# Setup staging of the adaLN weights, pacing of the output-weight preparation, and removal of unused DRAM copies of the V weight chunks

A Trainium2 kernel in Tile, reviewed for correctness before it was run.

## The reference

~~~python
import jax, jax.numpy as jnp
from jax import lax
import numpy as np
D_MODEL = 1024
BATCH = 1
SEQ = 4096
DEPTH = 1
HEAD_DIM = 64
SB_HEADS = 8
SW_HEADS = 8
SW_KV_HEADS = 2
SB_WIDTH = SB_HEADS * HEAD_DIM
SW_WIDTH = SW_HEADS * HEAD_DIM
SW_KV_WIDTH = SW_KV_HEADS * HEAD_DIM
MIX_WIDTH = SB_WIDTH + SW_WIDTH
WINDOW = 128
BLOCK = 128
RMS_EPS = 1e-6
NEG_INF = -1e30
IN_SPLIT_SIZES = (SB_WIDTH, SB_WIDTH, SB_WIDTH, SB_WIDTH, SW_WIDTH, SW_KV_WIDTH, SW_KV_WIDTH, SW_WIDTH)
IN_WIDTH = 4 * SB_WIDTH + 2 * SW_WIDTH + 2 * SW_KV_WIDTH
kernel_name = "hymba_stickbreak_swa_sink_adaln"
def rmsnorm(x, g):
    xf = x.astype(jnp.float32)
    y = xf * lax.rsqrt(jnp.mean(xf * xf, axis=-1, keepdims=True) + RMS_EPS)
    return (y * g.astype(jnp.float32)).astype(x.dtype)
def alibi_slopes(n):
    return jnp.asarray([2.0 ** (-8.0 * (h + 1) / n) for h in range(n)], dtype=jnp.float32)
def stick_breaking_attention(q, k, v):
    S, Dh = q.shape[1], q.shape[3]
    scale = Dh ** -0.5
    outs = []
    for start in range(0, S, BLOCK):
        end = start + BLOCK
        qb = q[:, start:end]
        kb = k[:, :end]
        vb = v[:, :end]
        z = jnp.einsum('bqhd,bkhd->bhqk', qb, kb).astype(jnp.float32) * scale
        qpos = start + jnp.arange(BLOCK)[:, None]
        kpos = jnp.arange(end)[None, :]
        causal = kpos < qpos
        log_beta = jax.nn.log_sigmoid(z)
        log_1mb = jnp.where(causal, jax.nn.log_sigmoid(-z), 0.0)
        later = lax.cumsum(log_1mb, axis=3, reverse=True) - log_1mb
        w = jnp.where(causal, jnp.exp(log_beta + later), 0.0)
        outs.append(jnp.einsum('bhqk,bkhd->bqhd', w.astype(v.dtype), vb))
    return jnp.concatenate(outs, axis=1)
def sliding_window_sink_attention(q, k, v, sinks, slopes):
    B, S, H, Dh = q.shape
    Hkv = k.shape[2]
    G = H // Hkv
    nb = S // BLOCK
    qb = q.reshape(B, nb, BLOCK, Hkv, G, Dh)
    def band(t):
        tb = t.reshape(B, nb, BLOCK, Hkv, Dh)
        prev = jnp.pad(tb[:, :-1], ((0, 0), (1, 0), (0, 0), (0, 0), (0, 0)))
        return jnp.concatenate([prev, tb], axis=2)
    kb, vb = band(k), band(v)
    s = jnp.einsum('bnqhgd,bnshd->bhgnqs', qb, kb).astype(jnp.float32) * (Dh ** -0.5)
    r = jnp.arange(BLOCK)[:, None]
    j = jnp.arange(2 * BLOCK)[None, :]
    rel = (BLOCK + r - j)
    kpos = (jnp.arange(nb)[:, None, None] - 1) * BLOCK + j[None]
    valid = (rel >= 0)[None] & (rel < WINDOW)[None] & (kpos >= 0)
    m = slopes.reshape(Hkv, G)[:, :, None, None, None]
    logits = s - m * rel.astype(jnp.float32)
    logits = jnp.where(valid, logits, NEG_INF)
    sink = jnp.broadcast_to(sinks.astype(jnp.float32).reshape(1, Hkv, G, 1, 1, 1),
                            logits.shape[:-1] + (1,))
    p = jax.nn.softmax(jnp.concatenate([logits, sink], axis=-1), axis=-1)[..., :-1]
    o = jnp.einsum('bhgnqs,bnshd->bnqhgd', p.astype(v.dtype), vb)
    return o.reshape(B, S, H, Dh)
def setup_inputs(seed: int = 0) -> dict:
    key = jax.random.key(seed)
    ks = jax.random.split(key, 11)
    D = D_MODEL
    x = jax.random.normal(ks[0], (BATCH, SEQ, D), jnp.float32)
    c = jax.random.normal(ks[1], (BATCH, D), jnp.float32)
    w_ada = jax.random.normal(ks[2], (DEPTH, D, 3 * D), jnp.float32) * (0.5 * D ** -0.5)
    b_ada = jax.random.normal(ks[3], (DEPTH, 3 * D), jnp.float32) * 0.01
    norm_g = 1.0 + 0.01 * jax.random.normal(ks[4], (DEPTH, D), jnp.float32)
    w_in = jax.random.normal(ks[5], (DEPTH, D, IN_WIDTH), jnp.float32) * (D ** -0.5)
    sinks = jax.random.normal(ks[6], (DEPTH, SW_HEADS), jnp.float32) * 0.5
    w_out = jax.random.normal(ks[7], (DEPTH, MIX_WIDTH, D), jnp.float32) * (MIX_WIDTH ** -0.5)
    final_g = 1.0 + 0.01 * jax.random.normal(ks[8], (D,), jnp.float32)
    return {"x": x, "c": c, "w_ada": w_ada, "b_ada": b_ada, "norm_g": norm_g,
            "w_in": w_in, "sinks": sinks, "w_out": w_out, "final_g": final_g}
def reference(x, c, w_ada, b_ada, norm_g, w_in, sinks, w_out, final_g):
    B, S, _ = x.shape
    slopes = alibi_slopes(SW_HEADS)
    offsets = np.cumsum(IN_SPLIT_SIZES)[:-1].tolist()
    cond = jax.nn.silu(c)
    for l in range(DEPTH):
        mod = cond @ w_ada[l] + b_ada[l]
        shift, scale, gate = jnp.split(mod, 3, axis=-1)
        h = rmsnorm(x, norm_g[l]) * (1.0 + scale[:, None, :]) + shift[:, None, :]
        proj = h @ w_in[l]
        sb_q, sb_k, sb_v, sb_g, sw_q, sw_k, sw_v, sw_g = jnp.split(proj, offsets, axis=-1)
        y_sb = stick_breaking_attention(
            sb_q.reshape(B, S, SB_HEADS, HEAD_DIM),
            sb_k.reshape(B, S, SB_HEADS, HEAD_DIM),
            sb_v.reshape(B, S, SB_HEADS, HEAD_DIM)).reshape(B, S, SB_WIDTH)
        y_sb = y_sb * jax.nn.silu(sb_g)
        y_sw = sliding_window_sink_attention(
            sw_q.reshape(B, S, SW_HEADS, HEAD_DIM),
            sw_k.reshape(B, S, SW_KV_HEADS, HEAD_DIM),
            sw_v.reshape(B, S, SW_KV_HEADS, HEAD_DIM),
            sinks[l], slopes).reshape(B, S, SW_WIDTH)
        y_sw = y_sw * jax.nn.silu(sw_g)
        y = jnp.concatenate([y_sb, y_sw], axis=-1) @ w_out[l]
        x = x + gate[:, None, :] * y
    return rmsnorm(x, final_g)
_drawn_inputs = setup_inputs
def setup_inputs(seed=0):
    import zlib
    import numpy as np
    out = dict(_drawn_inputs(seed))
    spreads = {}
    factors = {'b_ada': 8.0, 'norm_g': 8.0, 'sinks': 200.0, 'final_g': 200.0}
    for name, (base, spread) in spreads.items():
        noise = np.random.default_rng([zlib.crc32(name.encode()), seed]).standard_normal(out[name].shape)
        drawn = base * np.exp(spread * noise) if base else spread * noise
        out[name] = __import__('jax').numpy.asarray(drawn.astype(out[name].dtype))
    for name, factor in factors.items():
        out[name] = (out[name] * factor).astype(out[name].dtype)
    return out
~~~

## The kernel before

This version gave wrong values:

~~~text
output 0 (1, 4096, 1024): relative error 1.067e+00 (under 2e-2 is asked for); farthest at (0, 3203, 504): -1713.406494140625 for 790.6810913085938
~~~

Parts that the change does not touch are left out, as marked.

~~~python
from contextlib import ExitStack
import concourse.bass as bass
import concourse.tile as tile
from concourse import mybir
from concourse._compat import with_exitstack
F32 = mybir.dt.float32
F16 = mybir.dt.float16
BF16 = mybir.dt.bfloat16
I32 = mybir.dt.int32
AF = mybir.ActivationFunctionType
ALU = mybir.AluOpType
PSUM = bass.MemoryType.PSUM
DRAM = bass.MemoryType.DRAM
D = 1024
KD = D // 128
NCH = 26
SBQ, SBK, SBV, SBG, SWQ, SWK, SWV, SWG = 0, 4, 8, 12, 16, 20, 21, 22
T = 512
NB = T // 128
EPS = 1e-6
HS = 16.0
WS = 1024.0
PROJ = 1.0 / (HS * WS)
YS = 1.0 / 16.0
OUTS = 1.0 / (YS * WS)
NEG = -1e30
TICK = 5200.0
LAG, LAG2 = 7000.0, 2000.0
PASSES = ((0, 0), (0, 1), (1, 0))
class Kern:
    def __init__(self, tc, x, c, w_ada, b_ada, norm_g, w_in, sinks, w_out, final_g, out):
        self.tc, self.nc = tc, tc.nc
        self.x, self.c, self.w_ada, self.b_ada, self.norm_g = x[0], c, w_ada[0], b_ada, norm_g
        self.w_in, self.sinks, self.w_out, self.final_g, self.out = w_in[0], sinks, w_out[0], final_g, out[0]
        self.S = self.x.shape[0]
        self.NS = self.S // T
        self.general = False
    def open_const(self, ctx):
        tc, nc = self.tc, self.nc
        p = ctx.enter_context(tc.tile_pool(name="const", bufs=1))
        self.const = p
        d = ctx.enter_context(tc.tile_pool(name="dram", bufs=1, space=DRAM))
        self.wsc = [d.tile([128, KD, 2, 128], F16, name=f"wsc{i}") for i in range(NCH)]
        self.ident = p.tile([128, 128], F32, name="ident")
        self.wo = p.tile([128, KD, 2, D], F16, name="wo")
        self.wv = p.tile([128, KD, 2, 640], F16, name="wv")
        self.bias = p.tile([128, 256], BF16, name="bias")
        self.d1 = p.tile([128, 4, 256], BF16, name="d1")
        self.ones = p.tile([128, 1], F32, name="ones")
        self.fg = p.tile([128, D], F32, name="fg")
        self.a16 = p.tile([128, KD], F32, name="a16")
        self.s16 = p.tile([128, KD], F32, name="s16")
        self.sink = p.tile([128, 8], F32, name="sink")
        self.nsink = p.tile([128, 8], F32, name="nsink")
        self.mh = p.tile([128, 1], F32, name="mh")
        self.alive = p.tile([128, 4], F32, name="alive")
    def open_work(self, ctx, sfx, bufs):
        self.P = {}
        for nm, n in bufs.items():
            kw = dict(space=PSUM) if nm in ("mm", "z", "pv") else {}
            self.P[nm] = ctx.enter_context(self.tc.tile_pool(name=nm + sfx, bufs=n, **kw))
    def f32t(self):
        return self.P["f"].tile([128, D], F32, tag="f", name="f")
    def mm(self):
        return self.P["mm"].tile([128, 512], F32, tag="mm", name="mm")
    def setup_small(self):
        nc = self.nc
        P = self.P
        rows = P["f"].tile([40, 128], F32, tag="f", name="rows")
        nc.sync.dma_start(out=rows[0:8, :], in_=self.c.rearrange("o (k p) -> (o k) p", p=128))
        nc.sync.dma_start(out=rows[8:16, :], in_=self.norm_g.rearrange("o (k p) -> (o k) p", p=128))
        nc.sync.dma_start(out=rows[16:40, :], in_=self.b_ada.rearrange("o (k p) -> (o k) p", p=128))
        nc.gpsimd.memset(self.ident, 0.0)
        nc.gpsimd.affine_select(out=self.ident, in_=self.ident, pattern=[[-1, 128]],
                                compare_op=ALU.not_equal, fill=1.0, base=0, channel_multiplier=1)
        nc.vector.memset(self.mh, -0.5)
        nc.vector.memset(self.ones, 1.0)
        nc.vector.memset(self.alive, 0.0)
        ps = self.mm()
        nc.tensor.transpose(ps[:, 0:40], rows[:, :], self.ident[0:40, 0:40])
        col = self.const.tile([128, 40], F32, name="col")
        nc.vector.tensor_copy(col, ps[:, 0:40])
        cond = self.const.tile([128, KD], F32, name="cond")
        nc.scalar.activation(cond, col[:, 0:8], AF.Sigmoid)
        nc.vector.tensor_tensor(out=cond, in0=cond, in1=col[:, 0:8], op=ALU.mult)
        self.col, self.cond = col, cond
    def mod_part(self, which, k, st):
        nc = self.nc
        acc = self.fg
        ck = self.cond[:, k:k + 1]
        if k == 0:
            nc.vector.tensor_scalar(out=acc, in0=st, scalar1=ck, scalar2=None, op0=ALU.mult)
        else:
            nc.vector.scalar_tensor_tensor(out=acc, in0=st, scalar=ck, in1=acc, op0=ALU.mult, op1=ALU.add)
    def mod_load(self, which, k, st):
        self.nc.sync.dma_start(out=st, in_=self.w_ada[k * 128:(k + 1) * 128, which * D:(which + 1) * D])
    def mod_cols(self, which):
        nc = self.nc
        ps = self.P["pv"].tile([128, 512], F32, tag="pv", name="modps")
        for j in range(KD):
            nc.tensor.matmul(out=ps[:, j:j + 1], lhsT=self.fg[:, j * 128:(j + 1) * 128], rhs=self.ones[:, 0:1],
                             start=True, stop=True)
        mod = self.const.tile([128, KD], F32, name=f"mod{which}")
        o = 16 + which * KD
        nc.vector.tensor_tensor(out=mod, in0=ps[:, 0:KD], in1=self.col[:, o:o + KD], op=ALU.add)
        return mod
    def setup_x0(self):
        nc = self.nc
        stage = self.wo.rearrange("p m e n -> p m (e n)").bitcast(F32)
        xs = [self.x_load(self.x[b * 128:(b + 1) * 128, :]) for b in range(2)]
        for k in range(KD):
            self.mod_load(1, k, stage[:, k])
        xs += [self.x_load(self.x[b * 128:(b + 1) * 128, :]) for b in range(2, NB)]
        for k in range(KD):
            self.mod_load(0, k, stage[:, k])
        xT = self.P["hT"].tile([128, KD, T], F32, tag="hT", name="xT")
        for t in xs[:2]:
            self.x_norm(t)
        for k in range(KD):
            self.mod_part(1, k, stage[:, k])
        for t in xs[2:]:
            self.x_norm(t)
        scale = self.mod_cols(1)
        nc.vector.tensor_scalar(out=self.a16, in0=scale, scalar1=1.0, scalar2=HS, op0=ALU.add, op1=ALU.mult)
        nc.vector.tensor_tensor(out=self.a16, in0=self.a16, in1=self.col[:, 8:16], op=ALU.mult)
        for k in range(KD):
            ps = self.mm()
            for b in range(NB):
                nc.tensor.transpose(ps[:, b * 128:(b + 1) * 128], xs[b][:, k * 128:(k + 1) * 128], self.ident)
            nc.scalar.activation(xT[:, k, :], ps, AF.Identity, scale=self.a16[:, k:k + 1])
        self.stage_load()
        self.stage_load()
        self.stage_load()
        for k in range(KD):
            self.mod_part(0, k, stage[:, k])
        shift = self.mod_cols(0)
        self.stage_split()
        nc.vector.tensor_scalar(out=self.s16, in0=shift, scalar1=HS, scalar2=None, op0=ALU.mult)
        self.spare = xT
        hT = self.hT[0] = self.P["hT"].tile([128, KD, 2, T], F16, tag="hT", name="hT")
        for k in range(KD):
            nc.scalar.activation(hT[:, k, 0, :], xT[:, k, :], AF.Identity, bias=self.s16[:, k:k + 1])
            nc.vector.scalar_tensor_tensor(out=hT[:, k, 1, :], in0=xT[:, k, :], scalar=self.s16[:, k:k + 1],
                                           in1=hT[:, k, 0, :], op0=ALU.add, op1=ALU.subtract)
    def setup_masks(self):
        nc = self.nc
        nc.sync.dma_start(out=self.sink, in_=self.sinks.to_broadcast([128, 8]))
        nc.vector.tensor_scalar(out=self.nsink, in0=self.sink, scalar1=-1.0, scalar2=None, op0=ALU.mult)
        rel = self.P["y32"].tile([128, 256], F32, tag="y32", name="rel")
        nc.gpsimd.iota(rel, pattern=[[-1, 256]], base=128, channel_multiplier=1,
                       allow_small_or_imprecise_dtypes=True)
        nc.vector.tensor_scalar(out=self.bias, in0=rel, scalar1=-1.0, scalar2=None, op0=ALU.mult)
        nc.gpsimd.affine_select(out=self.bias, in_=self.bias, pattern=[[-1, 256]], compare_op=ALU.is_ge,
                                fill=NEG, base=128, channel_multiplier=1)
        nc.gpsimd.affine_select(out=self.bias, in_=self.bias, pattern=[[1, 256]], compare_op=ALU.is_ge,
                                fill=NEG, base=-1, channel_multiplier=-1)
        nc.gpsimd.memset(self.d1, 1.0)
        nc.gpsimd.affine_select(out=self.d1, in_=self.d1, pattern=[[0, 4], [1, 256]], compare_op=ALU.is_ge,
                                fill=0.0, base=-128, channel_multiplier=-1)
    def setup_wo_items(self):
        nc = self.nc
        st = {}
        def load(i):
            if i >= 2 * KD:
                return
            t = st[i] = self.spare.rearrange("p (a b) t -> p a (b t)", b=2)[:, i % 4, :]
            if i < KD:
                self.mod_load(2, i, t)
            else:
                nc.sync.dma_start(out=t, in_=self.w_out[(i - KD) * 128:(i - KD + 1) * 128, :])
        def gates(i):
            self.mod_part(2, i, st.pop(i))
            if i == KD - 1:
                gb = st["gb"] = self.fg
                for k in range(KD):
                    sl = gb[:, k * 128:(k + 1) * 128]
                    nc.vector.scalar_tensor_tensor(out=sl, in0=self.ident, scalar=self.col[:, 32 + k:33 + k], in1=sl,
                                                   op0=ALU.mult, op1=ALU.add)
                ones = self.f32t()[:, 0:128]
                nc.vector.memset(ones, 1.0)
                pss = [self.mm(), self.mm()]
                for n in range(2):
                    nc.tensor.matmul(out=pss[n], lhsT=ones, rhs=gb[:, n * 512:(n + 1) * 512], start=True, stop=True)
                for n in range(2):
                    nc.vector.tensor_scalar(out=gb[:, n * 512:(n + 1) * 512], in0=pss[n], scalar1=WS, scalar2=None,
                                            op0=ALU.mult)
        def wo(i):
            t = st.pop(i)
            m = i - KD
            nc.gpsimd.tensor_tensor(out=t, in0=t, in1=st["gb"], op=ALU.mult)
            nc.scalar.activation(self.wo[:, m, 0, :], t, AF.Copy)
            nc.gpsimd.tensor_tensor(out=self.wo[:, m, 1, :], in0=t, in1=self.wo[:, m, 0, :], op=ALU.subtract)
        def first():
            load(0)
            load(1)
        def step(i):
            load(i + 2)
            gates(i) if i < KD else wo(i)
        return [(0.0, first)] + [(0.0, lambda i=i: step(i)) for i in range(2 * KD)] + [(0.0, self.load_fg)]
    def stage_load(self):
        if self.spos[0] < len(self.sorder):
            c = self.sorder[self.spos[0]]
            self.spos[0] += 1
            st = self.f32t().rearrange("p (k n) -> p k n", n=128)
            self.nc.sync.dma_start(out=st, in_=self.w_in[:, c * 128:(c + 1) * 128].rearrange("(k p) n -> p k n", p=128))
            self.staged.append(st)
    def stage_split(self):
        nc = self.nc
        if self.spos[1] >= self.spos[0]:
            return
        c = self.sorder[self.spos[1]]
        self.spos[1] += 1
        st = self.staged.pop(0)
        if SBV <= c < SBV + 4:
            dst = self.wv[:, :, :, (c - SBV) * 128:(c - SBV + 1) * 128]
        elif c == SWV:
            dst = self.wv[:, :, :, 512:640]
        else:
            dst = self.wq[(0, c)] = self.P["w"].tile([128, KD, 2, 128], F16, tag="w", name="w")
        nc.scalar.activation(dst[:, :, 0, :], st, AF.Copy, scale=WS)
        nc.vector.scalar_tensor_tensor(out=dst[:, :, 1, :], in0=st, scalar=WS, in1=dst[:, :, 0, :],
                                       op0=ALU.mult, op1=ALU.subtract)
        nc.sync.dma_start(out=self.wsc[c][:], in_=dst)
    def w_prefetch(self, s, c):
        t = self.wq[(s, c)] = self.P["w"].tile([128, KD, 2, 128], F16, tag="w", name="w")
        self.nc.sync.dma_start(out=t, in_=self.wsc[c][:])
    def load_fg(self):
        self.nc.sync.dma_start(out=self.fg, in_=self.final_g.unsqueeze(0).to_broadcast([128, D]))
    def rinv(self, ssq):
        nc = self.nc
        r = self.P["sm"].tile([128, 1], F32, tag="r", name="r")
        nc.gpsimd.tensor_scalar(out=r, in0=ssq, scalar1=1.0 / D, scalar2=EPS, op0=ALU.mult, op1=ALU.add)
        nc.gpsimd.tensor_tensor(out=r, in0=r, in1=self.mh, op=ALU.pow)
        return r
    def x_load(self, src):
        xt = self.f32t()
        self.nc.sync.dma_start(out=xt, in_=src)
        return xt
    def ssq(self, xt):
        junk = self.P["h32"].tile([128, D], BF16, tag="h32", name="junk")
        ssq = self.P["sm"].tile([128, 1], F32, tag="ssq", name="ssq")
        self.nc.scalar.activation(junk, xt, AF.Square, accum_out=ssq)
        return self.rinv(ssq)
    def x_norm(self, xt):
        r = self.ssq(xt)
        self.nc.vector.tensor_scalar(out=xt, in0=xt, scalar1=r, scalar2=None, op0=ALU.mult)
    def x_items(self, s, row0):
        nc = self.nc
        st = {}
        def load(g):
            for b in (2 * g, 2 * g + 1):
                st[b] = self.x_load(self.x[bass.ds(row0 + b * 128, 128), :])
        def norm(g):
            for b in (2 * g, 2 * g + 1):
                self.x_norm(st[b])
        def tr(g, k):
            if g == 0 and k == 0:
                self.hT[s] = self.P["hT"].tile([128, KD, 2, T], F16, tag="hT", name="hT")
            hT = self.hT[s]
            ps = self.mm()
            for j in range(2):
                for i in range(2):
                    kk = k + j
                    nc.tensor.transpose(ps[:, j * 256 + i * 128: j * 256 + (i + 1) * 128],
                                        st[2 * g + i][:, kk * 128:(kk + 1) * 128], self.ident)
            h = self.P["h32"].tile([128, 2, 256], F32, tag="h32", name="h32")
            for j in range(2):
                kk = k + j
                nc.scalar.activation(h[:, j, :], ps[:, j * 256:(j + 1) * 256], AF.Identity,
                                     bias=self.s16[:, kk:kk + 1], scale=self.a16[:, kk:kk + 1])
            cols = slice(g * 256, (g + 1) * 256)
            nc.vector.tensor_copy(hT[:, k:k + 2, 0, cols], h)
            nc.gpsimd.tensor_tensor(out=hT[:, k:k + 2, 1, cols], in0=h, in1=hT[:, k:k + 2, 0, cols], op=ALU.subtract)
        out = []
        for g in range(2):
            out.append(([(0.0, lambda g=g: load(g))], [(0.0, lambda g=g: norm(g))],
                        [(440.0, lambda g=g, k=k: tr(g, k)) for k in range(0, KD, 2)]))
        return out
    def chunk_items(self, s, c, evac):
# ... lines 280 to 282 left out
        def part(k0):
            if k0 == 0:
                st["ps"] = self.mm()
                self.advance_w(s)
            elif k0 == 4 and s == 0 and self.spos[1] < 11:
                self.advance_w(s)
            w, hT, ps = self.wq[(s, c)], self.hT[s], st["ps"]
            for k in range(k0, k0 + 2):
                for i, (a, b) in enumerate(PASSES):
                    nc.tensor.matmul(out=ps, lhsT=w[:, k, a, :], rhs=hT[:, k, b, :],
                                     start=(k == 0 and i == 0), stop=(k == KD - 1 and i == 2))
            if k0 == KD - 2:
                evac(ps)
# ... lines 296 to 298 left out
        return items
    def split_heads(self, ps, dst, scale=(PROJ, PROJ)):
        nc = self.nc
        a, b = scale
        nc.scalar.activation(dst[0:64, 0], ps[0:64], AF.Copy, scale=a)
        nc.scalar.activation(dst[64:128, 1], ps[64:128], AF.Copy, scale=b)
        nc.vector.scalar_tensor_tensor(out=dst[64:128, 0], in0=ps[0:64], scalar=a, in1=dst[0:64, 0],
                                       op0=ALU.mult, op1=ALU.subtract)
        nc.vector.scalar_tensor_tensor(out=dst[0:64, 1], in0=ps[64:128], scalar=b, in1=dst[64:128, 1],
                                       op0=ALU.mult, op1=ALU.subtract)
    def evac_q(self, s, pair):
        def f(ps):
            nc = self.nc
            t = self.P["q"].tile([128, 2, 2, T], F16, tag="q", name="q")
            h = 2 * (pair - 4)
            self.split_heads(ps, t[:, 0], (PROJ, PROJ) if pair < 4 else (PROJ * 2.0 ** (h - 2), PROJ * 2.0 ** (h - 1)))
            nc.sync.dma_start(out=t[0:64, 1], in_=t[64:128, 0])
            nc.sync.dma_start(out=t[64:128, 1], in_=t[0:64, 0])
            self.q[(s, pair)] = t
        return f
    def evac_k(self, s, pair, pool):
        def f(ps):
            t = self.P[pool].tile([128, 2, T], F16, tag=pool, name=pool)
# ... lines 322 to 324 left out
    def evac_g(self, s, pair):
        def f(ps):
            nc = self.nc
            t = self.P["gs"].tile([128, T], F32, tag="gs", name="gs")
# ... lines 329 to 332 left out
    def v_items(self, s, blk0):
        nc = self.nc
        st = {}
        def evac(ps, tb, cols):
            if tb not in st:
                st[tb] = self.v[blk0 + tb] = self.P["v"].tile([128, 2, 640], F16, tag="v", name="v")
# ... lines 339 to 344 left out
        def part(tb, k0):
# ... lines 346 to 348 left out
            for k in range(k0, k0 + 2):
                for i, (b, a) in enumerate(PASSES):
                    nc.tensor.matmul(out=ps, lhsT=hT[:, k, b, tb * 128:(tb + 1) * 128], rhs=self.wv[:, k, a, 0:512],
                                     start=(k == 0 and i == 0), stop=(k == KD - 1 and i == 2))
            if k0 == KD - 2:
                evac(ps, tb, slice(0, 512))
        def shared(tb):
# ... lines 356 to 359 left out
            for k in range(KD):
                for i, (b, a) in enumerate(PASSES):
                    nc.tensor.matmul(out=ps, lhsT=hT[:, k, b, tb * 128:(tb + 1) * 128], rhs=self.wv[:, k, a, 512:640],
                                     start=(k == 0 and i == 0), stop=(k == KD - 1 and i == 2))
            if tb == NB - 1:
                for b in range(NB):
# ... lines 366 to 371 left out
    def att_s1(self, s, pair, g, st):
        nc = self.nc
        P = self.P
# ... lines 375 to 378 left out
        z = P["z"].tile([128, 4, 256], F32, tag="z", name="z")
        for h in range(2):
            kh = (pair - 4) // 2 if sw else h
            for i in range(2):
# ... lines 383 to 392 left out
                else:
                    for j in range(2):
                        nc.tensor.matmul(out=o, lhsT=q[:, j, h, cols], rhs=kt[:, kh, (qb - 1) * 128:(qb + 1) * 128],
                                         start=(j == 0), stop=(j == 1))
        if g == 0 and (not sw or pair == 7):
            nc.sync.dma_start(out=kp, in_=kt[:, :, T - 128:T])
        if not sw:
            nb = P["nb"].tile([128, 4, 256], F32, tag="nb", name="nb")
            be = P["beta"].tile([128, 4, 256], F32, tag="beta", name="beta")
            nc.scalar.activation(nb, z, AF.Sigmoid, scale=-0.125)
            nc.scalar.activation(be, z, AF.Sigmoid, scale=0.125)
            nc.gpsimd.affine_select(out=be[:, :, 128:256], in_=be[:, :, 128:256], pattern=[[0, 4], [-1, 128]],
                                    compare_op=ALU.is_ge, fill=0.0, base=-1, channel_multiplier=1)
            d1 = self.d1.rearrange("p u n -> p (u n)")[:, ::-1]
            nbf = nb.rearrange("p u n -> p (u n)")[:, ::-1]
# ... lines 408 to 415 left out
        else:
            sp = P["nb"].tile([128, 4, 256], F32, tag="nb", name="sp")
            p = P["beta"].tile([128, 4, 256], F32, tag="beta", name="p")
            nm = P["sm"].tile([128, 4], F32, tag="nm", name="nm")
            sm = P["sm"].tile([128, 4], F32, tag="smm", name="smm")
            es = P["sm"].tile([128, 4], F32, tag="es", name="es")
            h0 = (pair - 4) * 2
            first = (s == 0 and g == 0 and not self.general)
            for u in range(4):
                h = h0 + u // 2
                c0 = 128 if (first and u % 2 == 0) else 0
                bias = self.bias0 if (self.general and g == 0 and u % 2 == 0) else self.bias
                nc.vector.tensor_tensor_reduce(out=sp[:, u, c0:256], in0=z[:, u, c0:256], in1=bias[:, c0:256],
                                               scale=-2.0 ** -(h + 1), scalar=self.nsink[:, h:h + 1], op0=ALU.add, op1=ALU.min,
                                               accum_out=nm[:, u:u + 1])
            for u in range(4):
                c0 = 128 if (first and u % 2 == 0) else 0
                if c0:
                    nc.gpsimd.memset(p[:, u, 0:128], 0.0)
# ... lines 435 to 447 left out
    def split_w(self, st):
        nc = self.nc
        w = st["w32"]
        t = st["w"] = self.P["w16"].tile([128, 2, D], F16, tag="w16", name="w16")
        nc.scalar.activation(t[:, 0], w, AF.Copy, scale=WS)
        nc.vector.scalar_tensor_tensor(out=t[:, 1], in0=w, scalar=WS, in1=t[:, 0], op0=ALU.mult, op1=ALU.subtract)
    def att_s2(self, st):
        wT = st["wT"] = self.P["wT"].tile([128, 2, KD, 128], F16, tag="wT", name="wT")
        for e in range(2):
            self.nc.sync.dma_start_transpose(out=wT[:, e], in_=st["w"][:, e, :])
    def att_s3(self, s, pair, g, st, blk0):
        nc = self.nc
        sw = pair >= 4
        wT = st["wT"].rearrange("p e (h c) n -> p e h (c n)", h=2)
        pv = self.P["pv"].tile([128, 256], F32, tag="pv", name="pv")
        b = blk0 + 2 * g
        for n, (vb, c0, c1, o0) in enumerate(((b, 128, 384, 0), (b - 1, 0, 128, 0), (b + 1, 384, 512, 128))):
            v = self.v[vb]
            for i, (a, e) in enumerate(PASSES):
                for h in range(2):
                    vc = 512 + (pair - 4) // 2 * 64 if sw else pair * 128 + h * 64
                    nc.tensor.matmul(out=pv[h * 64:(h + 1) * 64, o0:o0 + c1 - c0], lhsT=v[:, a, vc:vc + 64],
                                     rhs=wT[:, e, h, c0:c1], start=(n == 0 and i == 0), stop=(n == 2 and i == 2),
                                     skip_group_check=True)
        cols = slice(g * 256, (g + 1) * 256)
        if self.general and not sw:
            nc.vector.tensor_copy(self.acc[:, pair, cols], pv)
            return
        self.gate(s, pair, g, pv)
    def gate(self, s, pair, g, pv):
        nc = self.nc
        if g == 0:
            self.yT[(s, pair)] = self.P["yT"].tile([128, 2, T], F16, tag="yT", name="yT")
        y = self.yT[(s, pair)]
        cols = slice(g * 256, (g + 1) * 256)
        y32 = self.P["y32"].tile([128, 256], F32, tag="y32", name="y32")
# ... lines 484 to 486 left out
    def o_items(self, s, tb, row0):
# ... lines 488 to 491 left out
        def part(n, m0):
            if n == 0 and m0 == 0:
                st["x"] = self.f32t()
                nc.sync.dma_start(out=st["x"], in_=self.x[rows, :])
            if m0 == 0:
                st["ps"] = self.mm()
            ps = st["ps"]
            for m in range(m0, m0 + 2):
                y = self.yT[(s, m)]
                for i, (a, b) in enumerate(PASSES):
                    nc.tensor.matmul(out=ps, lhsT=y[:, a, tb * 128:(tb + 1) * 128],
                                     rhs=self.wo[:, m, b, n * 512:(n + 1) * 512],
                                     start=(m == 0 and i == 0), stop=(m == 7 and i == 2))
            if m0 == 6:
                xt = st["x"]
                sl = slice(n * 512, (n + 1) * 512)
                nc.vector.scalar_tensor_tensor(out=xt[:, sl], in0=ps, scalar=OUTS, in1=xt[:, sl],
                                               op0=ALU.mult, op1=ALU.add)
                if n == 1:
                    r = self.ssq(xt)
                    nc.vector.scalar_tensor_tensor(out=xt, in0=xt, scalar=r, in1=self.fg, op0=ALU.mult, op1=ALU.mult)
                    nc.sync.dma_start(out=self.out[rows, :], in_=xt)
        for n in range(2):
            for m0 in range(0, 8, 2):
                items.append((1300.0, lambda n=n, m0=m0: part(n, m0)))
        return items
    def advance_w(self, s):
        if s == 0 and self.spos[1] < len(self.sorder):
            self.stage_load()
            self.stage_split()
        elif s != "G" and self.wpos < len(self.worder):
            self.w_prefetch(*self.worder[self.wpos])
            self.wpos += 1
    def main(self):
        nc = self.nc
        NS = self.NS
        self.hT, self.q, self.k, self.g, self.v, self.yT, self.wq = {}, {}, {}, {}, {}, {}, {}
        self.kp = [self.P["kp"].tile([128, 2, 128], F16, name=f"kp{i}") for i in range(5)]
        order = [SWK] + [SWG + p for p in range(4)] + [SWQ + p for p in range(4)]
        for p in range(4):
            order += [SBK + p, SBQ + p, SBG + p]
        self.worder = [(s, c) for s in range(1, NS) for c in order]
        self.sorder = [SWK, SWG, SWG + 1, SWG + 2, SBV, SWG + 3, SBV + 1, SWQ, SBV + 2, SBV + 3, SWV] + order[6:]
        self.spos, self.staged = [0, 0], []
        self.wpos = 0
        self.vready = {-1}
        self.setup_small()
        self.setup_masks()
        for i in range(5):
            nc.gpsimd.memset(self.kp[i], 0.0)
        v0 = self.P["v"].tile([128, 2, 640], F16, tag="v", name="v")
        nc.gpsimd.memset(v0, 0.0)
        self.v[-1] = v0
        self.setup_x0()
        self.stage_load()
        self.stage_split()
        fill = []
        ticks = []
        self.groups = []
        extra = []
        def add(items, after=-1):
            for ns, f in items:
                fill.append((ns, f, after))
                if extra and len(fill) % 2:
                    fill.append((0.0, extra.pop(0)[1], -1))
        def pair_groups(s, pair):
            for g in range(2):
                self.groups.append((len(fill), s, pair, g))
        last_group = {}
        for s in range(NS):
            add(self.chunk_items(s, SWK, self.evac_k(s, 4, "ksw")))
            for p in range(4):
                add(self.chunk_items(s, SWG + p, self.evac_g(s, 4 + p)))
            vi = self.v_items(s, s * NB)
            if s == 0:
                extra += self.setup_wo_items()
            add(self.chunk_items(s, SWQ, self.evac_q(s, 4)))
            pair_groups(s, 4)
            nv = 5 if s else 3
            vo = [0, 1, 4, 2, 3]
            for i in vo[:nv]:
                add(vi[i])
            for p in range(1, 4):
                add(self.chunk_items(s, SWQ + p, self.evac_q(s, 4 + p)))
                pair_groups(s, 4 + p)
                if s > 0:
                    add(self.o_items(s - 1, p - 1, (s - 1) * T), last_group[s - 1])
                elif p < 3:
                    add(vi[vo[2 + p]])
            if s > 0:
                add(self.o_items(s - 1, 3, (s - 1) * T), last_group[s - 1])
            xi = self.x_items(s + 1, (s + 1) * T) if s + 1 < NS else []
            for p in range(4):
                chunks = [self.chunk_items(s, SBK + p, self.evac_k(s, p, "ksb")),
                          self.chunk_items(s, SBQ + p, self.evac_q(s, p)),
                          self.chunk_items(s, SBG + p, self.evac_g(s, p))]
                for j, ch in enumerate(chunks):
                    for it in ch:
                        add([it])
                    pg = p - (1 if s == 0 else 0)
                    if xi and pg in (0, 1) and j == 2:
                        add(xi[pg][0])
                    if xi and pg in (1, 2) and j == 0:
                        add(xi[pg - 1][1])
                pair_groups(s, p)
                if xi and pg in (1, 2):
                    add(xi[pg - 1][2])
            assert not extra
            last_group[s] = len(self.groups) - 1
        for tb in range(NB):
            add(self.o_items(NS - 1, tb, (NS - 1) * T), last_group[NS - 1])
        G = self.groups
        state = [dict() for _ in G]
        nt = 2 * len(G) + 4
        done_s3 = [-1]
        def run_tick(t):
            g = t // 2
            if t % 2 == 1:
                if g < len(G):
                    self.split_w(state[g])
                    self.att_s2(state[g])
                return
            if g >= 2:
                _, s, p, gg = G[g - 2]
                self.att_s3(s, p, gg, state[g - 2], s * NB)
                state[g - 2] = None
                done_s3[0] = g - 2
            if g < len(G):
                _, s, p, gg = G[g]
                self.att_s1(s, p, gg, state[g])
        def ready(t, i):
            g = t // 2
            ok = True
            if t % 2 == 0:
                ok = g >= len(G) or G[g][0] <= i
                if g >= 2:
                    _, s, p, gg = G[g - 2]
                    ok = ok and (s * NB + 2 * gg + 1) in self.vready
            return ok
        start = [0.0]
        for ns, _, _ in fill:
            start.append(start[-1] + ns)
        pr = [start[G[2 * n][0]] + (LAG if G[2 * n][2] >= 4 else LAG2) for n in range(len(G) // 2)]
        pr.append(pr[-1] + 16000.0)
        due = [pr[j // 4] + (j % 4) * min(TICK, (pr[j // 4 + 1] - pr[j // 4]) / 4.0) for j in range(2 * len(G))]
        due += [pr[-1]] * (nt - len(due))
        t = 0
        for i, (ns, f, after) in enumerate(fill):
            while done_s3[0] < after or (t < nt and due[t] <= start[i] and ready(t, i)):
                run_tick(t)
                t += 1
# ... lines 643 to 646 left out
    def reach_flag(self):
        nc = self.nc
        m = self.P["sm"].tile([128, 1], F32, tag="ssq", name="am")
# ... lines 650 to 653 left out
        self.flag = self.const.tile([1, 1], I32, name="flag")
        nc.vector.tensor_scalar(out=self.flag, in0=m[0:1], scalar1=0.0, scalar2=None, op0=ALU.is_gt)
    def older(self, qb, idx):
        nc = self.nc
        P = self.P
        kt = P["kv"].tile([128, 8, 128], F16, tag="ko", name="ko")
        vt = P["kv"].tile([128, 2, 512], F16, tag="vo", name="vo")
        nc.sync.dma_start(out=kt, in_=self.kd[bass.ds(idx, 1)].rearrange("o p h n -> (o p) h n"))
        nc.sync.dma_start(out=vt, in_=self.vd[bass.ds(idx, 1)].rearrange("o p j n -> (o p) j n"))
        z = P["z"].tile([128, 8, 128], F32, tag="z", name="zo")
        for h in range(8):
# ... lines 665 to 667 left out
        st = {"w": P["w16"].tile([128, 2, D], F16, tag="w16", name="w16o")}
        for e in range(2):
            nb = P["nb"].tile([128, 4, 129], F32, tag="nb", name="nbo")
            be = P["beta"].tile([128, 4, 128], F32, tag="beta", name="beo")
            d1 = P["d1"].tile([128, 4, 129], F32, tag="d1", name="d1o")
# ... lines 673 to 689 left out
        pv = P["pv"].tile([128, 4, 128], F32, tag="pv", name="pvo")
# ... lines 691 to 698 left out
    def run_general(self, ctx):
        tc, nc = self.tc, self.nc
        NS = self.NS
# ... lines 702 to 704 left out
        dp = ctx.enter_context(tc.tile_pool(name="dramg", bufs=1, space=DRAM))
        nblk = NS * NB + 3
        self.kd = dp.tile([nblk, 128, 8, 128], F16, name="kd")
        self.vd = dp.tile([nblk, 128, 2, 512], F16, name="vd")
        gp = self.P["gp"]
        self.acc = gp.tile([128, 4, T], F32, name="acc")
        self.carry = gp.tile([128, NB, 8], F32, name="carry")
        self.bias0 = gp.tile([128, 256], BF16, name="bias0")
        vprev = gp.tile([128, 2, 640], F16, name="vprev")
        self.kp = [self.P["kp"].tile([128, 2, 128], F16, name=f"kpg{i}") for i in range(5)]
# ... lines 715 to 718 left out
        zero = self.P["f"].tile([128, 1024], F16, tag="f", name="zero")
        nc.vector.memset(zero, 0.0)
        for i in range(3):
            nc.sync.dma_start(out=self.kd[i], in_=zero.rearrange("p (h n) -> p h n", n=128))
            nc.sync.dma_start(out=self.vd[i], in_=zero.rearrange("p (j n) -> p j n", n=512))
        def run(items):
            for _, f in items:
                f()
        with tc.For_i(0, NS, 1) as s:
# ... lines 728 to 745 left out
            for tb in range(NB):
                nc.sync.dma_start(out=self.vd[bass.ds(s * NB + (tb + 3), 1)].rearrange("o p j n -> (o p) j n"),
                                  in_=self.v[tb][:, :, 0:512])
            chunk(SWK, self.evac_k("G", 4, "ksw"))
# ... lines 750 to 753 left out
            for p in range(4):
                chunk(SBK + p, self.evac_k("G", p, "ksb"))
                kt = self.k[("G", p)]
                for tb in range(NB):
                    nc.sync.dma_start(
                        out=self.kd[bass.ds(s * NB + (tb + 3), 1), :, 2 * p:2 * p + 2, :].rearrange(
                            "o p h n -> (o p) h n"),
# ... lines 761 to 776 left out
BUFS = dict(f=4, hT=2, w=3, q=2, ksb=2, ksw=1, kp=1, v=5, nb=1, beta=1, w16=1, wT=2, gs=5, h32=2, y32=1, yT=12, sm=2,
# ... lines 778 to 793 left out
_INS = ["x", "c", "w_ada", "b_ada", "norm_g", "w_in", "sinks", "w_out", "final_g"]
def kernel(**inputs):
# ... lines 796 to 800 left out
    for name in _INS:
        a = _np.ascontiguousarray(inputs[name])
        arrays[f"in_{name}_dram"] = a
        args.append(nc.dram_tensor(f"in_{name}_dram", a.shape, mybir.dt.from_np(a.dtype), kind="ExternalInput").ap())
    args.append(nc.dram_tensor("out_0_dram", tuple(inputs["x"].shape), F32, kind="ExternalOutput").ap())
# ... lines 806 to 810 left out
~~~

## The change

The change reworks how the adaLN weight slabs pass through the staging area that borrows the `wo` tile: each shift slab is loaded into its slot once the scale slab there has been used. The preparation of the gated output weights starts later, is spread more thinly among the projection items, and prefetches three slabs ahead instead of two. V weight chunks stay resident in `wv`, so their DRAM scratch tiles and the stores to them are dropped.

~~~diff
--- before.py
+++ after.py
@@ -13,8 +13,9 @@
 DRAM = bass.MemoryType.DRAM
 D = 1024
 KD = D // 128
 NCH = 26
+VCH = (8, 9, 10, 11, 21)
 SBQ, SBK, SBV, SBG, SWQ, SWK, SWV, SWG = 0, 4, 8, 12, 16, 20, 21, 22
 T = 512
 NB = T // 128
 EPS = 1e-6
@@ -39,9 +40,9 @@
         tc, nc = self.tc, self.nc
         p = ctx.enter_context(tc.tile_pool(name="const", bufs=1))
         self.const = p
         d = ctx.enter_context(tc.tile_pool(name="dram", bufs=1, space=DRAM))
-        self.wsc = [d.tile([128, KD, 2, 128], F16, name=f"wsc{i}") for i in range(NCH)]
+        self.wsc = {i: d.tile([128, KD, 2, 128], F16, name=f"wsc{i}") for i in range(NCH) if i not in VCH}
         self.ident = p.tile([128, 128], F32, name="ident")
         self.wo = p.tile([128, KD, 2, D], F16, name="wo")
         self.wv = p.tile([128, KD, 2, 640], F16, name="wv")
         self.bias = p.tile([128, 256], BF16, name="bias")
@@ -110,15 +111,14 @@
         xs = [self.x_load(self.x[b * 128:(b + 1) * 128, :]) for b in range(2)]
         for k in range(KD):
             self.mod_load(1, k, stage[:, k])
         xs += [self.x_load(self.x[b * 128:(b + 1) * 128, :]) for b in range(2, NB)]
-        for k in range(KD):
-            self.mod_load(0, k, stage[:, k])
         xT = self.P["hT"].tile([128, KD, T], F32, tag="hT", name="xT")
         for t in xs[:2]:
             self.x_norm(t)
         for k in range(KD):
             self.mod_part(1, k, stage[:, k])
+            self.mod_load(0, k, stage[:, k])
         for t in xs[2:]:
             self.x_norm(t)
         scale = self.mod_cols(1)
         nc.vector.tensor_scalar(out=self.a16, in0=scale, scalar1=1.0, scalar2=HS, op0=ALU.add, op1=ALU.mult)
@@ -190,12 +190,12 @@
             nc.gpsimd.tensor_tensor(out=t, in0=t, in1=st["gb"], op=ALU.mult)
             nc.scalar.activation(self.wo[:, m, 0, :], t, AF.Copy)
             nc.gpsimd.tensor_tensor(out=self.wo[:, m, 1, :], in0=t, in1=self.wo[:, m, 0, :], op=ALU.subtract)
         def first():
-            load(0)
-            load(1)
+            for i in range(3):
+                load(i)
         def step(i):
-            load(i + 2)
+            load(i + 3)
             gates(i) if i < KD else wo(i)
         return [(0.0, first)] + [(0.0, lambda i=i: step(i)) for i in range(2 * KD)] + [(0.0, self.load_fg)]
     def stage_load(self):
         if self.spos[0] < len(self.sorder):
@@ -219,9 +219,10 @@
             dst = self.wq[(0, c)] = self.P["w"].tile([128, KD, 2, 128], F16, tag="w", name="w")
         nc.scalar.activation(dst[:, :, 0, :], st, AF.Copy, scale=WS)
         nc.vector.scalar_tensor_tensor(out=dst[:, :, 1, :], in0=st, scalar=WS, in1=dst[:, :, 0, :],
                                        op0=ALU.mult, op1=ALU.subtract)
-        nc.sync.dma_start(out=self.wsc[c][:], in_=dst)
+        if c not in VCH:
+            nc.sync.dma_start(out=self.wsc[c][:], in_=dst)
     def w_prefetch(self, s, c):
         t = self.wq[(s, c)] = self.P["w"].tile([128, KD, 2, 128], F16, tag="w", name="w")
         self.nc.sync.dma_start(out=t, in_=self.wsc[c][:])
     def load_fg(self):
@@ -551,9 +552,9 @@
         extra = []
         def add(items, after=-1):
             for ns, f in items:
                 fill.append((ns, f, after))
-                if extra and len(fill) % 2:
+                if extra and len(fill) % 3 == 0:
                     fill.append((0.0, extra.pop(0)[1], -1))
         def pair_groups(s, pair):
             for g in range(2):
                 self.groups.append((len(fill), s, pair, g))
@@ -562,16 +563,16 @@
             add(self.chunk_items(s, SWK, self.evac_k(s, 4, "ksw")))
             for p in range(4):
                 add(self.chunk_items(s, SWG + p, self.evac_g(s, 4 + p)))
             vi = self.v_items(s, s * NB)
-            if s == 0:
-                extra += self.setup_wo_items()
             add(self.chunk_items(s, SWQ, self.evac_q(s, 4)))
             pair_groups(s, 4)
             nv = 5 if s else 3
             vo = [0, 1, 4, 2, 3]
             for i in vo[:nv]:
                 add(vi[i])
+            if s == 0:
+                extra += self.setup_wo_items()
             for p in range(1, 4):
                 add(self.chunk_items(s, SWQ + p, self.evac_q(s, 4 + p)))
                 pair_groups(s, 4 + p)
                 if s > 0:
~~~

## The check

The check is the build for the chip, then a run in the instruction-level simulator with its race detector on. The run must end, and the outputs must be finite and agree with the reference within bounds. The ways it can end:

A. it passes
B. a data race: two accesses to the same memory (SBUF, PSUM or DRAM) that nothing orders, a PSUM bank conflict among them
C. a semaphore race: a wait that different increments can meet, or an increment or clear that is not ordered with a wait and can change what the wait sees
D. deadlock or hang: instructions wait on each other for ever, whether the build finds the cycle, the simulator stops, or the run times out
E. NaN or inf turns up in an output or on the way
F. wrong values: finite, but they differ from the reference by more than the check allows
G. a read of memory that was never written or still holds another tile's data, or an access out of bounds
H. the build refuses the kernel: no space, an operand or instruction that the hardware rules do not allow, or a check of the builder such as low-precision accumulation
I. the chip stops the program with an error

## The review, before the run

**Staging area in `setup_x0` (highest risk).** `stage` is `self.wo` viewed as [128, 8, 1024] fp32, so it has exactly eight slots.
- The old code loaded all eight scale slabs, then all eight shift slabs into the same slots, and only then ran `mod_part(1, k, stage[:, k])`. In program order the scale sum therefore read shift weights.
- Scale and shift both have a spread of about 0.3. Swapping them changes h by about 40 %. With `norm_g` near 8 the logits are tens wide, so a relative error near 1 fits.
- The new loop runs `self.mod_part(1, k, stage[:, k])` and then `self.mod_load(0, k, stage[:, k])`. Load, read, reload, read is now the traced order for each slot, and Tile adds the write-after-read wait.
- There is no cycle. The reload waits on Vector work whose own load was issued earlier. The loads of `xs[2:]` are traced before the reloads.

**Accumulator `self.fg`.** Scale sums, `mod_cols(1)`, shift sums, `mod_cols(0)`, gate sums, `gb` and finally `load_fg` follow each other in traced order. `o_items` reads `fg` only from s = 1 on.

**Slots of `spare`.** The view `[:, i % 4, :]` has four slots of [128, 1024].
- `first` fills slots 0, 1 and 2.
- `step(i)` loads i+3 into slot (i-1) % 4, whose slab was consumed in `step(i-1)`. Slab i is in slot i % 4, and i+1 and i+2 take the other two. Depth three fits; depth four would not.
- The guard `i >= 2 * KD` stops the tail loads.

**Pacing of the extras.** There are 1 + 16 + 1 = 18 extras.
- With `len(fill) % 3 == 0`, an inserted extra moves the count to 1 mod 3, so one extra follows every two items.
- At four items per chunk or V group, fill holds 36 entries when the list is armed. `first` lands at 39, `step(7)` at 63 inside SWQ+3, `step(15)` at 87 inside SBK+1, and `load_fg` at 90 in SBQ+1.
- `xT` shares tag `hT` (two buffers) with `hT[1]`. `hT[1]` is first written in `tr(0, 0)`, after SBG+2, so every use of `spare` is traced before it. `assert not extra` holds.
- Extras cost 0.0 ns and `pair_groups` records indices into the same list. Tick due times therefore do not move, and `ready` remains consistent.

**Slots of `f` and `mm`.**
- `gates(7)` takes one `f` tile for `ones`. At SWQ+3 two staged weight tiles are outstanding, so three of four buffers are in use.
- It also takes two `mm` tiles while one projection accumulator is open. Even with only two buffers, `pss[0]` is freed by its own `tensor_scalar`, which does not need `pss[1]`. The previous schedule also inserted this step among items that hold an accumulator.
- The later pressure on `f` is unchanged. The staged splits that free it need no new `f` slot.

**Dropped DRAM tiles.** `VCH` (8 to 11 and 21) matches SBV to SBV+3 and SWV.
- `worder` is built from `order`, which holds only SWK, SWG, SWQ, SBK, SBQ and SBG, so `w_prefetch` never asks for a missing key in the main path.
- V matmuls read `self.wv`, which `stage_split` still fills.
- The visible `run_general` calls pass SWK and SBK chunks. Some of its lines are not shown; one that prefetched V or iterated over `wsc` would break the build. `v_items` reads `wv`, which makes that unlikely.

**PSUM.** `mod_cols` writes eight single-column groups in one bank. Each is complete before the next start. The Trainium skill's PSUM page says the start flag clears bits and not data, so earlier columns survive.

**Numerics.**
- Scaled h stays in the low thousands and weights times 1024 in the low hundreds, so fp16 hi/lo pairs do not overflow.
- The stacked q and k halves give all four cross products.
- Bias columns match: shift 16 to 23, scale 24 to 31, gate 32 to 39.
- Sinks in the hundreds are covered by the min with `nsink`.

**Least trusted place.** The old error could mask a second value fault in attention code that is partly unseen. The staging order alone explains its size, and the visible attention algebra checks out.

Chances: A 86 %, B 1 %, C 1 %, D 3 %, E 1 %, F 5 %, G 1 %, H 2 %, I 0 %.

Forecast: A

## The result

The version passed the check.

## Why

The version passed. The run before it gave finite but wrong values, with a relative error of 1.067.

**The staging slots decide the result.** `stage` is `self.wo` viewed as eight fp32 slots of 1024.
- Before, all eight `self.mod_load(0, k, stage[:, k])` stood ahead of the loop of `self.mod_part(1, k, stage[:, k])`. Tile follows traced order, so the scale sum read the shift slabs that had replaced the scale slabs. That is ordered, so no race was reported; it is simply the wrong data.
- Now each trip runs `self.mod_part(1, k, stage[:, k])` and then `self.mod_load(0, k, stage[:, k])`. The read precedes the overwrite in the trace, and Tile makes the DMA wait for the Vector read. The later `self.mod_part(0, k, stage[:, k])` waits for that DMA.
- With the two lines of the loop exchanged, the old fault would return (not run).
- No wait closes a circle. A reload waits for a Vector instruction whose inputs (its own slab, `cond` and the sum so far) are all traced earlier, and the loads of `xs[2:]` are traced before the reloads.

**Prefetch depth over four `spare` slots.** The slot is `[:, i % 4, :]`, and `step` calls `load(i + 3)` before `gates(i)` or `wo(i)`. Slab i+3 goes to slot (i-1) % 4, whose slab `step(i-1)` has used. A depth of four would write slot i % 4 just before its reader and repeat the same kind of fault (not run).

**Lifetime of `spare`.** It is `xT`, and it shares the two buffers of tag `hT` with `hT[0]` and `hT[1]`.
- The 18 extras are armed at 36 entries, counting four items per chunk or V group. With `len(fill) % 3 == 0` they stand at entries 39, 42 and so on. `step(15)` falls at 87 and `load_fg` at 90, in SBK+1 and SBQ+1.
- `hT[1]` is first written in `tr(0, 0)`, after SBG+2, so every use of `spare` is traced earlier.
- A much sparser rule such as `% 5` would put `step(15)` after `tr(0, 0)`. `hT[1]` would then need a buffer whose last reader is traced later (not run).

**`self.fg`.** It holds the scale sums, the shift sums, the gate sums, `gb` and at last `final_g`. `load_fg` is the last extra, behind the last `in1=st["gb"]`. The first reader of the final weights is in `o_items`, added from s = 1 on.

**`self.wo`.** The `wo(i)` extras overwrite the staging bytes only after the traced `mod_part(0, ...)` reads. The matmuls in `o_items` come later still.

**Dropped DRAM tiles.** `VCH` names SBV to SBV+3 and SWV. `worder` is built from `order`, which has none of them, and the V matmuls read `self.wv`. A V chunk in `order` would have raised a missing key in `w_prefetch` (not run).

**PSUM in `mod_cols`.** Eight one-column groups share a bank, each started and stopped by one matmul. The Trainium skill's PSUM page says a start clears the status bits and leaves the data, so finished columns survive.

**What the evidence does not settle.** The staging order, the depth, the pacing and the dropped stores changed together, and no run separates them. By reading, only the staging order changes values: the others keep producer before consumer in both versions, and the dropped stores had no reader in the main path. Whether the check entered `run_general`, partly left out above, is not shown.

## On a chip

The Trainium skill's page on activation LUTs gives budgets of 40 ULP for sigmoid and 400 for exp. Those are small beside the 2e-2 bound, but nothing shown runs this kernel on a chip. Nothing shown times the new pacing there either.

## The review in hindsight

The forecast was right. Its deciding step was to trace the eight `stage` slots in both versions: "Load, read, reload, read is now the traced order for each slot". That explained the earlier wrong values and showed that the cause was gone. Counting the extras to entries 87 and 90 then closed the question of `spare` against `hT[1]`.

One sentence is loose: "Swapping them changes h by about 40 %". Nothing was swapped. In the old code the shift sum read the shift slabs, which were right; only the scale sum read the wrong slabs, with its own bias added from `self.col`. The size estimate still fits, since it compares two independent sums of spread about 0.3.

The 5 % kept for wrong values matched the doubt named as the least trusted place, a second value fault hidden behind the first. The passing run rules out one large enough to exceed the check's bounds on these inputs.

## What to carry to other kernels

When two sets of slabs pass through the same slots, write the traced order for one slot: load, read, reload, read. A framework that orders accesses by the trace will faithfully deliver the wrong slab if the reload is traced before the read, and the run ends with wrong values and no race. For a prefetch of depth d over n slots that are views `[:, i % n, :]` of one tile, check that slot (i + d) % n was last read before the load is issued; when the load stands ahead of the read in a step, d must be at most n - 1. When pacing moves, count where the last use falls against the next tile that needs the buffer.
